# A change to a kernel

A Trainium2 kernel in Tile. Each change is traced through the code before it is run; then its result is given, and at the end why.

## The inputs

From the reference program:

~~~python
D_MODEL = 1024
BATCH = 1
SEQ = 1024
DEPTH = 1
D_MIX = D_MODEL
POOL_WIDTH = D_MIX // 4
POOL_WINDOWS = (2, 4, 8, 16)
N_POOL_GROUPS = len(POOL_WINDOWS)
POOL_GROUP_DIM = POOL_WIDTH // N_POOL_GROUPS
SSD_WIDTH = D_MIX - POOL_WIDTH
SSD_HEAD_DIM = 64
SSD_HEADS = SSD_WIDTH // SSD_HEAD_DIM
SSD_GROUPS = 4
SSD_HEADS_PER_GROUP = SSD_HEADS // SSD_GROUPS
SSD_STATE = 128
SSD_CONV = 4
SSD_CHUNK = 128
SSD_CONV_DIM = SSD_WIDTH + 2 * SSD_GROUPS * SSD_STATE
IN_PROJ_DIM = POOL_WIDTH + SSD_WIDTH + SSD_CONV_DIM + SSD_HEADS
N_EXPERT_GROUPS = 4
EXPERTS_PER_GROUP = 8
N_EXPERTS = N_EXPERT_GROUPS * EXPERTS_PER_GROUP
TOP_K = 2
EXPERT_FF = 512
MOE_BLOCK = 128
NORM_EPS = 1e-6
N_MIXERS = 4
HEAD_DIM = 64
N_Q_HEADS = D_MODEL // HEAD_DIM
N_KV_HEADS = 4
GQA_GROUP = N_Q_HEADS // N_KV_HEADS
ATTN_Q_DIM = N_Q_HEADS * HEAD_DIM
ATTN_KV_DIM = N_KV_HEADS * HEAD_DIM
ATTN_IN_DIM = ATTN_Q_DIM + 2 * ATTN_KV_DIM
SWA_WINDOW = 128
SWA_BLOCK = 128
MOBA_BLOCK = 256
def setup_inputs(seed=0):
    out = dict(first_inputs(seed))
    for name, value in second_inputs(seed + 1).items():
        if name != "x":
            out[name + "_2"] = value
    return out
def setup_inputs(seed=0):
    import zlib
    import numpy as np
    out = dict(_drawn_inputs(seed))
    spreads = {}
    factors = {'b_group': 6.06,
     'b_router': 4.984,
     'norm_mix_2': 5.799,
     'norm_ffn_2': 4.076,
     'swa_sinks_2': 31.464}
    for name, (base, spread) in spreads.items():
        noise = np.random.default_rng([zlib.crc32(name.encode()), seed]).standard_normal(out[name].shape)
        drawn = base * np.exp(spread * noise) if base else spread * noise
        out[name] = __import__('jax').numpy.asarray(drawn.astype(out[name].dtype))
    for name, factor in factors.items():
        out[name] = (out[name] * factor).astype(out[name].dtype)
    return out
~~~

## The kernel

This version passes the check below. Parts that the changes do not touch are left out, as marked.

~~~python
from contextlib import ExitStack
import numpy as _np
import concourse.bacc as _bacc
import concourse.bass as bass
import concourse.tile as _tile
from concourse import mybir
from concourse.masks import make_identity
F32 = mybir.dt.float32
F32R = mybir.dt.float32r
BF16 = mybir.dt.bfloat16
I32 = mybir.dt.int32
U32 = mybir.dt.uint32
# ... lines 13 to 15 left out
T = 1024
D = 1024
NT = 8
KC = 8
P = 128
EPS = 1e-6
def _view(ap, offset, dims):
    return bass.AP(tensor=ap.tensor, offset=ap.offset + offset, ap=dims)
class _K:
    def __init__(self, es, nc, tc, I, out, dump=None, stop=99):
        self.nc, self.tc, self.I, self.out = nc, tc, I, out
        self.dump = dump
# ... lines 28 to 30 left out
        self.slab = ent(tc.tile_pool(name="slab", bufs=1))
        self.small = ent(tc.tile_pool(name="small", bufs=2))
        self.psum = ent(tc.tile_pool(name="psum", bufs=1, space=bass.MemoryType.PSUM))
        self.acc_i = 0
    def S(self, i, shape=(P, 1024), dt=F32):
        return self.slab.tile(list(shape), dt, name=f"s{i}")
    def C(self, name, shape, dt=F32):
        return self.const.tile(list(shape), dt, name=name)
    def W(self, name, shape, dt=F32, bufs=None):
        if name == "hraw":
            bufs = 3
        return self.small.tile(list(shape), dt, name=name, bufs=bufs)
    def W1(self, name, shape, dt=F32):
        return self.small.tile(list(shape), dt, name=name, bufs=1)
    def bank(self, tag, shape=(P, 512), dt=F32):
        return self.psum.tile(list(shape), dt, name=tag)
    def acc(self, shape=(P, 512)):
        t = self.bank(f"a{self.acc_i % 3}", shape)
        self.acc_i += 1
        return t
    def constants(self):
        nc, I = self.nc, self.I
        cr = self.S(31, [8, P])
        nc.sync.dma_start(cr, I["c"].rearrange("a (b p) -> (a b) p", p=P))
        self.ident = self.C("ident", [P, P])
# ... lines 56 to 62 left out
        self.mhalf = self.C("mhalf", [P, 1])
# ... lines 64 to 89 left out
        self.sums, self.rr = self.C("sums", [P, 8, 2]), self.C("rr", [P, 8])
# ... lines 91 to 111 left out
    def vcol(self, name, j, n=1):
        b, r = self.vecs[name]
        o = 128 * b + r + j
        return self.vc[:, o:o + n]
    def x_and_ada(self):
        nc, I = self.nc, self.I
# ... lines 118 to 121 left out
        acc = [self.S(42), self.S(41)]
        pm = self.bank("t0")
        ring = (31, 32, 33, 34, 35, 36, 37, 38, 39, 40)
        raws = {}
# ... lines 126 to 146 left out
        def scale(k):
            c = self.cs[:, k:k + 1]
            sc = raws[k][1]
# ... lines 150 to 156 left out
        def norm(t):
            junk = self.S(29 + t % 2)
# ... lines 159 to 162 left out
        def turn(half, ks):
            for k in ks:
                pt = self.bank(("a0", "a1", "a2", "t2", "r0", "r1")[k % 6])
                for i in range(4):
                    nc.tensor.transpose(pt[:, i * P:(i + 1) * P], xt[4 * half + i][:, k * P:(k + 1) * P], self.ident)
                nc.scalar.activation(xT[k][:, half * 512:(half + 1) * 512], pt, AF.Copy)
# ... lines 169 to 195 left out
        sh, sc = self.modc[:, 0:8], self.modc[:, 8:16]
# ... lines 197 to 232 left out
    def rstd(self, ss, out, n):
        self.nc.vector.tensor_scalar(out, ss, 1.0 / n, EPS, op0=ALU.mult, op1=ALU.add)
        self.nc.gpsimd.tensor_tensor(out, out, self.mhalf[:out.shape[0]].to_broadcast(list(out.shape)), op=ALU.pow)
    def h_transposed(self, xn, t0, scale, hi, lo, ks=range(KC)):
        nc = self.nc
        for k in ks:
            pt = self.acc()
            for i in range(4):
                nc.tensor.transpose(pt[:, i * P:(i + 1) * P], xn[i][:, k * P:(k + 1) * P], self.ident)
            sl = slice(t0 * P, t0 * P + 512)
            nc.scalar.activation(hi[k][:, sl], pt, AF.Copy, scale=scale[:, k:k + 1])
            nc.vector.scalar_tensor_tensor(lo[k][:, sl], pt, scale[:, k:k + 1], hi[k][:, sl],
                                           op0=ALU.mult, op1=ALU.subtract)
    def w_tile(self, w, col, m, ring):
        nc = self.nc
        i = self.wi
        self.wi += 1
        raw = self.S(ring[0][i % len(ring[0])], [P, KC, m])
        nc.sync.dma_start(raw, w[:, :, col:col + m])
        hi = self.S(ring[1][i % len(ring[1])], [P, KC, m], F32R)
        lo = self.S(ring[2][i % len(ring[2])], [P, KC, m], F32R)
        nc.scalar.activation(hi, raw, AF.Copy)
        nc.vector.tensor_sub(lo, raw, hi)
        return hi, lo
    def proj_half(self, wt, m, hi, lo, h, evac):
        nc = self.nc
        wh, wl = wt
        ps = self.acc()
        for k in range(KC):
            for n, (a, b) in enumerate(((wh, hi), (wh, lo), (wl, hi))):
                nc.tensor.matmul(ps[:m], a[:, k, :], b[k][:, h * 512:(h + 1) * 512],
                                 start=(k == 0 and n == 0), stop=(k == KC - 1 and n == 2))
        evac(h, ps)
    def proj_T(self, wt, m, hi, lo, evac):
        nc = self.nc
        wh, wl = wt
        ps = [self.acc(), self.acc()]
# ... lines 270 to 276 left out
    def phase1(self):
        nc, I = self.nc, self.I
        self.wi = 0
        ring = ([16, 17], [18, 19], [20, 21])
        self.constants()
        xT = self.x_and_ada()
        hi, lo = [], []
# ... lines 284 to 395 left out
        x4 = self.W1("x4", [P, 1024])
        def ssd(p, c):
            cs = slice(c * P, (c + 1) * P)
            hs = slice(6 * p, 6 * p + 6)
            pt = self.bank("t0")
# ... lines 401 to 408 left out
            pr = [self.bank("r0"), self.bank("r1")]
# ... lines 410 to 474 left out
        def pool_windows(j):
            eng = nc.gpsimd
            src = uT[j]
            bufs = [self.S(33), self.S(34)]
            last = 2 * j + 1
            for lv in range(last + 1):
                sh = 1 << lv
                dst = bufs[lv % 2]
                pr = slice(64, P) if lv == last else slice(0, P)
                eng.tensor_tensor(dst[pr, sh:], src[pr, sh:], src[pr, :T - sh], op=ALU.add)
                eng.tensor_copy(dst[pr, :sh], src[pr, :sh])
                src = dst
            for h in range(2):
                pr = slice(64 * h, 64 * h + 64)
# ... lines 489 to 495 left out
        def pool_map(j, h):
            ps = self.acc()
            sl = slice(h * 512, h * 512 + 512)
            nc.tensor.matmul(ps, wp[j], uT[j][:, sl], start=True, stop=True)
            sc = self.vcol("pool_scale", j)
# ... lines 501 to 503 left out
        def gate(p, h):
            sl = slice(h * 512, h * 512 + 512)
# ... lines 506 to 508 left out
        def group_norm(p, h):
            sl = slice(h * 512, h * 512 + 512)
# ... lines 511 to 521 left out
            for jj in (0, 2, 1):
                j = 3 * p + jj
                ps = self.acc()
                for i in range(4):
                    src = rb[:, i, :] if jj == 1 else r2[:, i, jj // 2:jj // 2 + 1].to_broadcast([P, P])
# ... lines 527 to 529 left out
        def split_y(js, h):
            sl = slice(h * 512, h * 512 + 512)
# ... lines 532 to 566 left out
        ring = ([16, 17], [18, 19, 43], [20, 21, 44])
# ... lines 568 to 615 left out
    def w_rows(self, src, half, k, raw_slot, hi_slot, lo_slot):
# ... lines 617 to 619 left out
        hi = self.S(hi_slot, dt=F32R)
        lo = self.S(lo_slot, dt=F32R)
# ... lines 622 to 624 left out
    def out_weights(self, half, slots, raws):
        nc = self.nc
        w_out = self.I["w_out"].rearrange("a (k p) n -> (a p) k n", p=P)
        W = []
# ... lines 629 to 648 left out
    def phase2(self):
        nc, I = self.nc, self.I
        V = nc.vector
        def tile_half(t, half, W, g):
            ts_ = slice(t * P, (t + 1) * P)
            sl = slice(half * 512, half * 512 + 512)
# ... lines 655 to 661 left out
        self.x1 = []
# ... lines 663 to 673 left out
        for t in range(2, 8):
            tile_half(t, 0, self.W0, self.g1[0])
            if t == 5:
                W1 = self.out_weights(1, (23, 24, 25, 39, 29, 30, 40, 41), (16, 42))
# ... lines 678 to 687 left out
        with self.tc.manual_schedule(engines={E.DVE, E.Activation, E.Pool}):
# ... lines 689 to 695 left out
            def some(n):
                for _ in range(n):
# ... lines 698 to 701 left out
            mm(6, "t0")
# ... lines 703 to 712 left out
            for _ in self.route(6, 8):
                pass
            self.h2_rows(6, nc.gpsimd)
            self.h2_rows(7, nc.gpsimd)
            self.dispatch()
    def router_start(self):
# ... lines 719 to 725 stand in the diff
            n = 1
            for d in shape[1:]:
                n *= d
            i = next(i for i in range(len(arena)) if used[i] + n <= 1024)
            ap = arena[i][:shape[0], used[i]:used[i] + n]
            used[i] += n
            if len(shape) == 3:
                ap = ap.rearrange("p (a b) -> p a b", b=shape[2])
            if len(shape) == 4:
                ap = ap.rearrange("p (a b c) -> p a b c", b=shape[2], c=shape[3])
            return ap
        self.A = A
        io = A("io", [P, 64])
        nc.gpsimd.iota(io, pattern=[[1, 64]], base=0, channel_multiplier=0, allow_small_or_imprecise_dtypes=True)
        io128 = A("io128", [P, P])
        nc.gpsimd.iota(io128, pattern=[[1, P]], base=0, channel_multiplier=0, allow_small_or_imprecise_dtypes=True)
        strict = self.C("strict", [P, P], BF16)
        V.tensor_sub(strict, self.tri, self.ident)
        onesb = self.C("onesb", [P, P], BF16)
        V.memset(onesb, 1.0)
        vi = self.S(34, [P, 16], I32)
        nc.gpsimd.iota(vi, pattern=[[1, 2], [256, 8]], base=-2048, channel_multiplier=2)
# ... lines 748 to 754 stand in the diff
        io128b = A("io128b", [P, 64])
        nc.gpsimd.tensor_scalar(io128b, io, 128.0, None, op0=ALU.mult)
        rio = A("rio", [E_, 32])
        nc.gpsimd.tensor_scalar(rio, io[0:E_, 0:32], -1.0, 31.0, op0=ALU.mult, op1=ALU.add)
        nc.gpsimd.tensor_scalar(rio[:, 0:1], rio[:, 0:1], 65536.0, None, op0=ALU.add)
        capt, baset, t_ = A("capt", [E_, 32]), A("baset", [E_, 32]), A("lt", [E_, 32])
        i32 = io[0:E_, 0:32]
        G = nc.gpsimd
        G.tensor_scalar(capt, i32, -3.0, 112.0, op0=ALU.mult, op1=ALU.add)
        G.tensor_scalar(capt, capt, 32.0, None, op0=ALU.max)
        for last, add in self.STEPS:
            if last == 5:
                G.tensor_scalar(capt, capt, 128.0, None, op0=ALU.min)
            G.tensor_scalar(t_, i32, last + 0.5, float(add), op0=ALU.is_lt, op1=ALU.mult)
            G.tensor_add(capt, capt, t_)
        G.tensor_scalar(baset, i32, -1.0, 0.0, op0=ALU.add, op1=ALU.max)
        G.tensor_scalar(t_, baset, float(self.N3), None, op0=ALU.min)
        G.tensor_scalar(baset, baset, float(self.N2), None, op0=ALU.min)
        G.tensor_add(baset, baset, t_)
        G.tensor_add(baset, baset, i32)
        G.tensor_scalar(baset, baset, 128.0, None, op0=ALU.mult)
        zero = self.S(43 - 2, [P, 256], BF16) if False else A("zero", [P, P]).bitcast(BF16)
# ... lines 777 to 795 left out
    def logit_parts(self):
        nc = self.nc
        V = nc.vector
        hT, pl = {}, {}
        def sq(t, h):
            nc.scalar.activation(self.W("hraw", [P, 512]), self.x1[t][:, h * 512:(h + 1) * 512], AF.Square,
                                 accum_out=self.sums[:, t, h:h + 1])
# ... lines 803 to 806 left out
        def tr(t, h):
            if h == 0:
                hT[t] = self.S((28, 42)[t % 2], [P, 2, 512])
            pr = self.bank(f"r{h}")
# ... lines 811 to 819 left out
        def lg(t):
            V.scalar_tensor_tensor(self.lg[:, t, :], pl[t][:, 0:36], self.rr[:, t:t + 1], self.br,
                                   op0=ALU.mult, op1=ALU.add)
        return sq, tr, mm, stat, lg
    def logits(self, t):
# ... lines 825 to 830 left out
        mm(t, "t0")
        lg(t)
    def h2_rows(self, t, e):
        nc = self.nc
        r = self.rr[:, t:t + 1]
        h2 = self.S(26 + t % 2)
        if e is nc.vector:
            e.scalar_tensor_tensor(h2, self.x1[t], r, self.sc2b, op0=ALU.mult, op1=ALU.mult)
        else:
            nc.scalar.activation(h2, self.x1[t], AF.Copy, scale=r)
# ... lines 841 to 846 stand in the diff
        nc = self.nc
        V = nc.vector
        A = self.A
        io, _, strict, onesb, _, _, iom = self.rt[:7]
        zero = self.rt[-1]
        n = t1 - t0
        ts_ = slice(t0, t1)
        gl, el = self.lg[:, ts_, 0:4], self.lg[:, ts_, 4:36]
        oh, sb = self.oh, self.sb
        bc = lambda ap, m: ap[:, :, None].to_broadcast([P, n, m])
        row = lambda ap, m: ap[:, None, 0:m].to_broadcast([P, n, m])
        ix = A(f"ix{t0}", [P, n])
        def top1(src, m, oh, mx):
            V.tensor_reduce(mx, src, axis=AX.X, op=ALU.max)
            yield
            V.tensor_tensor(oh, src, bc(mx, m), op=ALU.is_ge)
# ... lines 863 to 865 left out
            V.tensor_reduce(ix, oh, axis=AX.X, op=ALU.min)
# ... lines 867 to 889 left out
    def dispatch(self):
        nc = self.nc
        V = nc.vector
        A = self.A
        io, io128, strict, onesb, val, ioc, iom, io128b, rio, capt, baset, zero = self.rt
        NB, NTAIL = self.NB, self.NTAIL
        NCOL = NB + NTAIL
        oh = self.oh
        E_ = 32
# ... lines 899 to 901 left out
        junk = A("junk", [E_, 32])
# ... lines 903 to 912 left out
        V.scalar_tensor_tensor(key, cnt, 32.0, rio, op0=ALU.mult, op1=ALU.add)
# ... lines 914 to 916 left out
        poh = A("poh", [E_, 32])
        V.tensor_scalar(poh, io[0:E_, 0:32], pos, None, op0=ALU.is_equal)
        rsum(cap, poh, capt)
        rsum(base, poh, baset)
        V.tensor_sub(over, cntc, cap)
        tl = A("tl", [E_, NTAIL + 1])
        nov = tl[:, NTAIL:]
        rsum(nov, over.to_broadcast([E_, 8]), io128b[0:E_, 0:8], ALU.is_gt)
        rows = self.bank("t0")
        def row_of(c, i):
            nc.tensor.transpose(rows[:, 32 * i:32 * i + 32], c.to_broadcast([E_, P]), id32)
            return rows[:, None, 32 * i:32 * i + 32].to_broadcast([P, 8, 32])
        pi = self.bank("a1")
        nc.tensor.matmul(pi[0:E_, 0:1], self.tri[0:E_, 0:E_], nov, start=True, stop=True)
        caprow, baserow = row_of(cap, 0), row_of(base, 1)
        V.scalar_tensor_tensor(shift, nov, 128.0, cap, op0=ALU.mult, op1=ALU.add)
        V.tensor_add(shift, shift, base)
        V.tensor_scalar(shift, shift, float(-NB * P), None, op0=ALU.add)
        V.scalar_tensor_tensor(shift, pi[0:E_, 0:1], 128.0, shift, op0=ALU.mult, op1=ALU.subtract)
        shiftrow = row_of(shift, 2)
        rk = A("rk", [P, 8, 32])
        self.hold_act = nc.scalar.activation(rk, self.pk[:, 0:256].rearrange("p (t e) -> p t e", e=32), AF.Copy)
        at, ov = A("at", [P, 8, 32]), A("ov", [P, 8, 32])
# ... lines 940 to 946 stand in the diff
        V.tensor_copy(self.ints[:, 0:32], pi[0:1, 64:96])
        V.tensor_copy(self.ints[:, 32:32 + NTAIL], tl[0:1, 0:NTAIL])
        V.tensor_copy(self.ints[:, 32 + NTAIL:], pi[0:1, 96 + NTAIL:97 + NTAIL])
        V.tensor_tensor(ov, ov, shiftrow, op=ALU.mult)
        V.tensor_tensor(at, at, ov, op=ALU.add)
        tmp = A("tmp", [P, 2, 8, 32])
        V.tensor_tensor(tmp, oh, at[:, None].to_broadcast([P, 2, 8, 32]), op=ALU.mult)
        row = A("row", [P, 16])
        V.tensor_reduce(row, tmp.rearrange("p k t e -> p (k t) e"), axis=AX.X, op=ALU.add)
        ri = A("ri", [P, 16]).bitcast(I32)
        plc, colr = A("plc", [P, 16]), A("colr", [P, 16])
        V.tensor_copy(ri, row)
        V.tensor_scalar(ri, ri, 127, None, op0=ALU.bitwise_and)
# ... lines 960 to 962 left out
        boh = self.S(15, [P, 16, NCOL])
        bv = self.S(41, [P, 16, NCOL], F32R)
        one = lambda e, q0, q1: e.tensor_tensor(
            soh[q0 // 8][:, q0 % 8:q0 % 8 + q1 - q0], io128[:, None, :].to_broadcast([P, q1 - q0, P]),
            plc[:, q0:q1, None].to_broadcast([P, q1 - q0, P]), op=ALU.is_equal)
        for q in range(6):
            nc.gpsimd.tensor_scalar(soh[0][:, q], io128, plc[:, q:q + 1], None, op0=ALU.is_equal)
        V.tensor_tensor(boh, io128b[:, None, 0:NCOL].to_broadcast([P, 16, NCOL]),
                        colr[:, :, None].to_broadcast([P, 16, NCOL]), op=ALU.is_equal)
        V.tensor_tensor(bv, boh, val[:, :, None].to_broadcast([P, 16, NCOL]), op=ALU.mult)
# ... lines 973 to 975 left out
        pt = self.bank("a0")
        qs = [0, 1, 2, 3, 4, 5, 8, 9, 10, 11, 12, 13, 14, 15, 6, 7]
        for i, q in enumerate(qs):
            nc.tensor.matmul(pt[:, 0:NCOL], soh[q // 8][:, q % 8], bv[:, q, :], start=(i == 0), stop=(i == 15))
        tf = A("tf", [P, NCOL])
# ... lines 981 to 988 stand in the diff
        for i in range(2):
            V.tensor_scalar(gi[:, i:i + 1], gi[:, i:i + 1], 6 - i, None, op0=ALU.logical_shift_right)
        V.tensor_copy(gf, gi)
        self.cut = {}
        c0 = NB - 16
        for i, (G, n) in enumerate(((2, self.N64), (4, self.N32))):
            self.cut[G] = c0
            c0 += n
        self.dstp = self.C("dstp", [P, 16], I32)
        self.gtp = self.C("gtp", [P, 16])
        dp = A("dp", [P, 16])
        def parts_of(src, bank):
            for G, n in ((2, self.N64), (4, self.N32)):
                c, M = self.cut[G], P // G
                o = c - (NB - 16)
                for g in range(G):
                    nc.tensor.matmul(bank[M * g:M * g + M, o:o + n], self.ident[0:M, 0:M], src[0:M, c:c + n],
                                     start=True, stop=True)
            return bank
        pd = parts_of(tf, self.bank("t1"))
        for i, (G, n) in enumerate(((2, self.N64), (4, self.N32))):
# ... lines 1010 to 1013 left out
    def gates(self):
        nc = self.nc
        V = nc.vector
        A = self.A
        soh, boh, parts_of = self.place
        NCOL = self.NB + self.NTAIL
# ... lines 1020 to 1024 left out
        V.tensor_tensor(gs, gl, bc(gmx, 4), op=ALU.subtract)
        nc.scalar.activation(gs, gs, AF.Exp)
        pg = A("pg", [P, 8])
        V.tensor_reduce(pg, gs, axis=AX.X, op=ALU.add)
# ... lines 1029 to 1052 left out
        V.tensor_copy(self.gtp, parts_of(self.gt, self.bank("t0"))[:, 0:16])
    N3, N2 = 1, 5
    N64, N32 = 10, 6
    NB = 32 + 1 + 5
    NTAIL = 20
# ... lines 1058 to 1060 left out
        for last, add in self.STEPS:
# ... lines 1062 to 1066 left out
    def phase4(self):
        nc, I = self.nc, self.I
        V = nc.vector
        w13 = I["w13"].rearrange("a e (k p) n -> (a e) k p n", p=P)
        w2 = I["w2"].rearrange("a e (k p) n -> (a e) k p n", p=P)
        self.g2b = self.W1("x4", [P, 1024])
        self.bcast_into(self.g2b, self.modc[:, 40:48])
# ... lines 1074 to 1083 stand in the diff
            self.pi += 1
            return [self.bank(t) for t in p]
        def rbank():
            self.ri += 1
            return self.bank(f"r{self.ri % 2}")
        pre = []
        def raw_weights(src):
            raw = self.S(self.raws[self.rawi % len(self.raws)])
            self.rawi += 1
            nc.sync.dma_start(raw, src)
            return raw
        def weights(src):
            raw = src if any(src is a for a in pre) else raw_weights(src)
# ... lines 1097 to 1099 left out
            lo = self.S(27 + i, dt=F32R)
            with ExitStack() as es:
                if self.spi <= 3:
                    es.enter_context(self.tc.issue_after(self.hold.ins))
                    es.enter_context(self.tc.issue_after(self.hold_act.ins))
# ... lines 1105 to 1110 stand in the diff
            nc.gpsimd.indirect_dma_start(
                out=x[0:n], out_offset=None, in_=self.h2d[:, :],
                in_offset=bass.IndirectOffsetOnAxis(ap=self.toki[0:n, b:b + 1], axis=0),
                bounds_check=T - 1, oob_is_err=False)
            return x
        def rows(b, n):
# ... lines 1117 to 1121 left out
            for h in range(2):
                pr = rbank()
                for k in range(4):
                    nc.tensor.transpose(pr[:, k * P:(k + 1) * P], x[:, (4 * h + k) * P:(4 * h + k + 1) * P], self.ident)
                nc.scalar.activation(xh[:, h], pr, AF.Copy)
                V.tensor_sub(xl[:, h], pr, xh[:, h])
            return xh, xl
        def up(bs, wsrc, n=None):
            xs = [rows(b, min(P, n - P * i) if n else P) for i, b in enumerate(bs)]
            ps = [pair() for b in bs]
            for k in range(KC):
                wh, wl = weights(wsrc(k))
# ... lines 1134 to 1146 left out
        def down(bs, acts, wsrc, last=False):
            at = []
            for act in acts:
                pt = rbank()
# ... lines 1151 to 1154 left out
                nc.scalar.activation(aT[:, 0], pt, AF.Copy)
                V.tensor_sub(aT[:, 1], pt, aT[:, 0])
                at.append(aT)
            ps = [pair() for b in bs]
            for k in range(4):
                wh, wl = weights(wsrc(k))
                s = slice(k * P, (k + 1) * P)
                for aT, pp in zip(at, ps):
                    for n, (a, w) in enumerate(((0, wh), (0, wl), (1, wh))):
# ... lines 1164 to 1166 left out
            for b, pp in zip(bs, ps):
                y = self.S(41 + self.yi % 2)
                self.yi += 1
                for h in range(2):
                    sl = slice(h * 512, (h + 1) * 512)
                    if last:
                        V.scalar_tensor_tensor(y[:, sl], pp[h], self.gt[:, b:b + 1], self.g2b[:, sl],
                                               op0=ALU.mult, op1=ALU.mult)
                    else:
# ... lines 1176 to 1184 stand in the diff
            xT = self.S(self.xring[0][self.xi % len(self.xring[0])], [P, 8, M])
            self.xi += 1
            pr = rbank()
            for k in range(8):
                nc.tensor.transpose(pr[:, k * M:(k + 1) * M], x[0:M, k * P:(k + 1) * P], self.ident[0:M, 0:M])
            nc.scalar.activation(xT, pr[:, 0:8 * M].rearrange("p (k m) -> p k m", m=M), AF.Copy)
            ps = pair()[0]
            for k in range(KC):
                w = raw_weights(wsrc(k)).rearrange("p (h g n) -> p h g n", h=2, g=G)
                for g in range(G):
                    nc.tensor.matmul(ps[M * g:M * g + M, 0:N], xT[:, k, :], w[:, :, g, :],
                                     start=(k == 0), stop=(k == 7))
            act = self.W("hraw", [P, 512])[:, 0:N // 2]
# ... lines 1198 to 1200 left out
        def down_small(b, act, G, wsrc):
            M, N = P // G, D // G
            nch = N // 256
            pt = rbank()
            for c in range(nch):
                nc.tensor.transpose(pt[:, c * P:(c + 1) * P], act[:, c * P:(c + 1) * P], self.ident)
            aT = self.S(self.aring[self.ai % len(self.aring)], [P, nch, P])
            self.ai += 1
            nc.scalar.activation(aT, pt[:, 0:nch * P].rearrange("p (c n) -> p c n", n=P), AF.Copy)
            ps = pair()[0]
            for k in range(4):
                w = raw_weights(wsrc(k))
                j = (k // nch) * M
                for g in range(G):
                    nc.tensor.matmul(ps[M * g:M * g + M, 0:N], aT[:, k % nch, j:j + M], w[:, g * N:(g + 1) * N],
                                     start=(k == 0), stop=(k == 3))
            y = self.S(41 + self.yi % 2)[:, 0:N]
            self.yi += 1
            j = b - (self.NB - 16)
            for g in range(G):
# ... lines 1221 to 1230 stand in the diff
        order = [0, 16, 6, 17, 7, 18, 2, 26, 8, 19, 1, 27, 20, 9, 21, 28, 3, 22, 10, 23, 4, 24, 11, 29, 5, 25, 12,
                 30, 13, 14, 15, 31]
        prev = None
        for pi, p in enumerate(order):
# ... lines 1235 to 1239 left out
            else:
                ep = nc.values_load(self.ints[0:1, p:p + 1], engines=ES, min_val=0, max_val=31)
                s13 = lambda k, ep=ep: w13[bass.ds(ep, 1), k].rearrange("a p n -> (a p) n")
                s2 = lambda k, ep=ep: w2[bass.ds(ep, 1), k].rearrange("a p n -> (a p) n")
            if p < 16:
                acts = up(bs, s13, n)
                step = lambda bs=bs, acts=acts, s2=s2, pi=pi: down(bs, acts, s2, last=pi >= 30)
            else:
                G = 2 if p < 16 + self.N64 else 4
                act = up_small(bs[0], n, G, s13)
                step = lambda b=bs[0], act=act, G=G, s2=s2: down_small(b, act, G, s2)
            if p == 0:
                with self.tc.issue_after(self.hold.ins):
                    self.gates()
            if prev is not None:
                prev()
            prev = step
        prev()
# ... lines 1258 to 1264 stand in the diff
        nov = nc.values_load(self.ints[0:1, 32 + NTAIL:], min_val=0, max_val=NTAIL)
        with ExitStack() as es:
            for j in range(NTAIL):
                es.enter_context(self.tc.If(nov > j))
                bs = [self.NB + j]
                ej = nc.values_load(self.ints[0:1, 32 + j:33 + j], engines=ES, min_val=0, max_val=31)
                acts = up(bs, lambda k: w13[bass.ds(ej, 1), k].rearrange("a p n -> (a p) n"))
                down(bs, acts, lambda k: w2[bass.ds(ej, 1), k].rearrange("a p n -> (a p) n"))
    def norm_rows(self, x, dst, w=None):
        nc = self.nc
        ss = self.W("ss", [P, 2])
        junk = self.W("hraw", [P, 512])
        for h in range(2):
            nc.scalar.activation(junk, x[:, h * 512:(h + 1) * 512], AF.Square, accum_out=ss[:, h:h + 1])
        r = self.W("rs", [P, 1])
        nc.vector.tensor_add(r, ss[:, 0:1], ss[:, 1:2])
        self.rstd(r, r, D)
# ... lines 1282 to 1284 left out
            nc.vector.scalar_tensor_tensor(dst, x, r, w, op0=ALU.mult, op1=ALU.mult)
    def row_dma(self, name, slot):
        dst = self.S(slot)
        self.nc.sync.dma_start(dst, _view(self.I[name], 0, [[0, P], [1, D]]))
# ... lines 1289 to 1380 stand in the diff
        for t in range(8):
            ts_ = slice(t * P, (t + 1) * P)
            ps = self.acc()
            for k in range(8):
                wh, wl = wv[k // 4]
# ... lines 1386 to 1400 stand in the diff
        oh = [self.S(b, [P, 8, P], F32R) for b in range(8)]
        ol = [self.S(8 + b, [P, 8, P], F32R) for b in range(8)]
        SB = (("a0", "a1"), ("r0", "r1"))
        def scores(idx):
            b, kv = divmod(idx, 4)
            qs = slice(b * P, (b + 1) * P)
# ... lines 1407 to 1413 stand in the diff
                    i = 2 * g2 + e
                    h = 4 * kv + i
                    pr = slice(64 * (h % 2), 64 * (h % 2) + 64)
                    nc.tensor.matmul(ps[:, 256 * e:256 * e + nk], qT[h // 2][pr, qs],
                                     kd[kv][pr, b * P - 128 + k0:(b + 1) * P], start=True, stop=True)
                    V.tensor_tensor_reduce(out=sc[:, i, 0:nk], in0=ps[:, 256 * e:256 * e + nk],
                                           in1=bias[kv][:, i, k0:256], scale=1.0, scalar=sink[:, h:h + 1],
                                           op0=ALU.add, op1=ALU.max, accum_out=m[:, i:i + 1])
            nm = self.W("anm", [P, 4])
            V.tensor_scalar(nm, m, -1.0, None, op0=ALU.mult)
            es = self.W("aes", [P, 4])
            V.tensor_sub(es, sink[:, 4 * kv:4 * kv + 4], m)
            den = self.W("aden", [P, 4])
            for i in range(4):
                nc.scalar.activation(sc[:, i, 0:nk], sc[:, i, 0:nk], AF.Exp, bias=nm[:, i:i + 1],
                                     accum_out=den[:, i:i + 1])
# ... lines 1430 to 1432 left out
            nc.gpsimd.tensor_tensor(sc[:, :, 0:nk], sc[:, :, 0:nk], den[:, :, None].to_broadcast([P, 4, nk]),
                                    op=ALU.mult)
            return sc
        def turn(idx, sc):
            out = []
            for kt in range(2 if idx >= 4 else 1):
                pt = self.bank(f"t{kt}", [P, 4, P])
                for i in range(4):
                    nc.tensor.transpose(pt[:, (i % 2) * 2 + i // 2, :], sc[:, i, kt * P:(kt + 1) * P], self.ident)
                pT = self.W(("m", "hraw")[kt], [P, 4, P])
                if kt == 0:
                    nc.scalar.activation(pT, pt, AF.Copy)
                else:
                    V.tensor_copy(pT, pt)
                out.append(pT)
            return out
# ... lines 1449 to 1459 left out
        sc, tp = {}, {}
        AHEAD = 3
        for idx in range(32 + AHEAD):
# ... lines 1463 to 1469 left out
        W = [self.w_rows(w_out[:, k, :], 0, k, [42, 39][k % 2], 23 + k, [32, 33, 34, 35, 36, 37, 38, 31][k])
             for k in range(8)]
        for t in range(8):
# ... lines 1473 to 1478 left out
            for h in range(2):
                sl = slice(h * 512, h * 512 + 512)
                V.tensor_add(x[t][:, sl], x[t][:, sl], ps[h])
    def phase6(self):
        nc, I = self.nc, self.I
        V = nc.vector
        x = self.x1
        FF = 22
        hi = [self.S(k, dt=F32R) for k in range(8)]
        lo = [self.S(8 + k, dt=F32R) for k in range(8)]
        for half in range(2):
            xn = []
# ... lines 1491 to 1496 left out
        ring = ([16, 39], [40, 41], [42, 31])
# ... lines 1498 to 1501 left out
        def up(j):
# ... lines 1503 to 1507 left out
            def evac(h, ps):
                sl = slice(h * 512, (h + 1) * 512)
# ... lines 1510 to 1522 left out
        def down(js, last):
            for t in range(8):
                ts_ = slice(t * P, (t + 1) * P)
# ... lines 1526 to 1531 left out
                for h in range(2):
                    sl = slice(h * 512, h * 512 + 512)
# ... lines 1534 to 1552 left out
def _build(nc, tc, I, out, dump=None, stop=99):
# ... lines 1554 to 1570 left out
    I = {n: nc.dram_tensor(n, a.shape, mybir.dt.from_np(a.dtype), kind="ExternalInput").ap() for n, a in arrays.items()}
# ... lines 1572 to 1582 left out
~~~

## The check

Each version is built for the chip and then run in the instruction-level simulator with its race detector on. The run must end, and the outputs must be finite and agree with the reference within bounds. A version can fail by a data race, a semaphore race, a deadlock, NaN or inf, wrong values, a read of memory that it has not written, or a refusal by the build. The simulator fills memory that was never written with NaN and refuses most reads of bytes that still belong to an earlier tile. Tile gives a tile its slot at its first write; tiles of one tag take their slots in the order in which the code first writes them, while other ready work may be reordered; a deadlock over slots is found when the kernel is built.

## Change 1, to the kernel above

~~~diff
--- before.py
+++ after.py
@@ -719,7 +719,7 @@
         nc, I, tc = self.nc, self.I, self.tc
         V = nc.vector
         self.h2d = tc.dram_tile([T, D], F32, name="h2d")
-        self.ybuf = tc.dram_tile([2 * T, D], F32, name="ybuf")
+        self.x2d = tc.dram_tile([T + P, D], F32, name="x2d")
         arena = [self.S(i) for i in (31, 32, 35, 36)]
         used = [0] * len(arena)
         def A(name, shape):
@@ -748,7 +748,7 @@
         val = A("val", [P, 16])
         V.tensor_copy(val, vi)
         E_ = 32
-        ioc = A("ioc", [E_, 1])
+        ioc = A("ioc", [P, 1])
         nc.gpsimd.iota(ioc, pattern=[[0, 1]], base=0, channel_multiplier=1, allow_small_or_imprecise_dtypes=True)
         iom = A("iom", [P, 32])
         nc.gpsimd.tensor_scalar(iom, io[:, 0:32], -100.0, None, op0=ALU.add)
@@ -841,6 +841,7 @@
             e.tensor_mul(h2, h2, self.sc2b)
         e.tensor_add(h2, h2, self.sh2b)
         nc.sync.dma_start(self.h2d[t * P:(t + 1) * P, :], h2)
+        nc.sync.dma_start(self.x2d[t * P:(t + 1) * P, :], self.x1[t])
         if self.dump and "h2" in self.dump:
             nc.sync.dma_start(self.dump["h2"][t * P:(t + 1) * P, :], h2)
     def route(self, t0, t1):
@@ -940,7 +941,7 @@
         V.tensor_tensor(ov, rk, caprow, op=ALU.is_ge)
         V.tensor_tensor(at, rk, baserow, op=ALU.add)
         V.tensor_scalar(tl[:, 0:NTAIL], io[0:E_, 0:NTAIL], pi[0:E_, 0:1], None, op0=ALU.is_ge)
-        nc.tensor.matmul(pi[0:1, 64:96], ioc, poh, start=True, stop=True)
+        nc.tensor.matmul(pi[0:1, 64:96], ioc[0:E_], poh, start=True, stop=True)
         nc.tensor.matmul(pi[0:1, 96:96 + NTAIL + 1], self.ones[0:E_, 0:1], tl, start=True, stop=True)
         self.ints = self.C("ints", [1, 32 + NTAIL + 1], I32)
         V.tensor_scalar(tl[0:1, 0:NTAIL], pi[0:1, 96:96 + NTAIL], 31.0, None, op0=ALU.min)
@@ -981,8 +982,13 @@
         V.tensor_scalar(tf, pt[:, 0:NCOL], 2048.0, None, op0=ALU.add)
         self.dsti = self.C("dsti", [P, NCOL], I32)
         self.toki = self.C("toki", [P, NCOL], I32)
+        V.tensor_copy(self.toki, tf)
+        self.hold = V.tensor_scalar(self.toki, self.toki, 1, None, op0=ALU.logical_shift_right)
+        tp = A("tp", [P, NCOL])
+        V.tensor_copy(tf, self.toki)
+        V.tensor_scalar(tp, tf, float(T), ioc, op0=ALU.is_ge, op1=ALU.mult)
+        V.tensor_add(tf, tf, tp)
         V.tensor_copy(self.dsti, tf)
-        self.hold = V.tensor_scalar(self.toki, self.dsti, 1, None, op0=ALU.logical_shift_right)
         gi = self.C("gi", [P, 2], I32)
         gf = self.C("gf", [P, 2])
         nc.gpsimd.iota(gi, pattern=[[0, 2]], base=0, channel_multiplier=1)
@@ -1074,10 +1080,11 @@
         xg = [self.S(39 + i) for i in range(2)]
         for x in xg:
             nc.gpsimd.memset(x, 0.0)
+        nc.sync.dma_start(self.x2d[T:, :], xg[0])
         self.rawi = self.spi = self.xi = self.gi = self.ai = self.yi = self.pi = self.ri = 0
         self.xring = ((31, 32, 33), (35, 36, 37))
         self.aring = (14, 15, 16)
-        self.raws = tuple(range(14)) + (30, 26, 38, 34)
+        self.raws = tuple(range(14)) + (30, 26, 38, 34) + (18, 19, 20, 21, 43, 44, 17, 22)
         PAIRS = (("a0", "a1"), ("a2", "t0"), ("t1", "t2"))
         def pair():
             p = PAIRS[self.pi % 3]
@@ -1105,6 +1112,9 @@
                 nc.scalar.activation(hi, raw, AF.Copy)
                 V.tensor_sub(lo, raw, hi)
             return hi, lo
+        def scatter(out, idx, y, n):
+            nc.gpsimd.indirect_dma_start(out=out, out_offset=bass.IndirectOffsetOnAxis(ap=idx, axis=0), in_=y,
+                                         in_offset=None, bounds_check=n - 1, oob_is_err=True, compute_op=ALU.add)
         def gather(b, n):
             x = xg[self.gi % len(xg)]
             self.gi += 1
@@ -1176,9 +1186,7 @@
                         nc.scalar.activation(y[:, sl], pp[h], AF.Copy, scale=self.gt[:, b:b + 1])
                 if not last:
                     nc.gpsimd.tensor_mul(y, y, self.g2b)
-                nc.gpsimd.indirect_dma_start(
-                    out=self.ybuf[:, :], out_offset=bass.IndirectOffsetOnAxis(ap=self.dsti[:, b:b + 1], axis=0),
-                    in_=y, in_offset=None, bounds_check=2 * T - 1, oob_is_err=False)
+                scatter(self.x2d[:, :], self.dsti[:, b:b + 1], y, T + P)
         def up_small(b, n, G, wsrc):
             M, N = P // G, D // G
             x = gather(b, n)
@@ -1221,10 +1229,7 @@
                 m = slice(M * g, M * g + M)
                 V.scalar_tensor_tensor(y[m], ps[m, 0:N], self.gtp[m, j:j + 1], self.g2b[m, g * N:(g + 1) * N],
                                        op0=ALU.mult, op1=ALU.mult)
-            nc.gpsimd.indirect_dma_start(
-                out=self.ybuf.rearrange("t (g n) -> (t g) n", g=G),
-                out_offset=bass.IndirectOffsetOnAxis(ap=self.dstp[:, j:j + 1], axis=0),
-                in_=y, in_offset=None, bounds_check=2 * T * G - 1, oob_is_err=False)
+            scatter(self.x2d.rearrange("t (g n) -> (t g) n", g=G), self.dstp[:, j:j + 1], y, (T + P) * G)
         ES = [mybir.EngineType.SP]
         caps = [1] + [3] * self.N3 + [2] * (self.N2 - self.N3) + [1] * (31 - self.N2)
         first = [sum(caps[:p]) for p in range(32)]
@@ -1258,7 +1263,7 @@
         self.fw = self.row_dma("final_norm_w", 32)
         self.qkv = I["swa_w_in_2"].rearrange("a (k p) n -> (a p) k n", p=P)
         self.wi = 0
-        self.qw = [self.w_tile(self.qkv, j * P, P, ([16, 39], [34, 36], [38, 31])) for j in range(2)]
+        self.qw = [self.w_tile(self.qkv, j * P, P, ([16, 39], [34, 36, 41], [38, 31, 42])) for j in range(2)]
         self.xring, self.aring, self.raws = ((33,), (35,)), (14, 15), tuple(range(14))
         del xg[0]
         NTAIL = self.NTAIL
@@ -1289,92 +1294,121 @@
         return dst
     def phase5(self):
         nc, I = self.nc, self.I
-        V = nc.vector
-        x = self.x1
+        V, G = nc.vector, nc.gpsimd
         fw = self.fw
-        yv = self.ybuf.rearrange("(t p k) n -> t p k n", p=P, k=2)
-        ring = ([16, 39], [40, 41], [42, 31])
         w = self.qkv
-        nmix = self.vcol("norm_mix_2", 0, 8)
-        yslots = (0, 1, 2, 3, 4, 5, 6, 7, 8, 9, 33, 35, 37, 40, 41, 42)
-        ys = []
+        ring = ([16, 39], [34, 36, 41], [38, 31, 42])
+        fm = self.C("fm", [P, 8])
+        G.tensor_mul(fm, self.vcol("norm_mix_2", 0, 8), self.vcol("final_norm_w", 0, 8))
+        x = []
         for t in range(8):
-            ys.append([self.S(yslots[2 * t + e]) for e in range(2)])
-            for e in range(2):
-                nc.sync.dma_start(ys[t][e], yv[t, :, e, :])
-        xn = [self.S(23 + t) for t in range(8)]
-        sums = self.sums
-        def combine(t):
-            ya, yb = ys[t]
-            if t in (3, 5, 7):
-                nc.gpsimd.tensor_add(ya, ya, yb)
-            else:
-                V.tensor_add(x[t], x[t], yb)
-            V.tensor_add(x[t], x[t], ya)
-        def squares(t):
-            z = xn[t]
-            V.tensor_mul(z, x[t], fw)
-            junk = self.W("hraw", [P, 1024], BF16)
-            nc.scalar.activation(junk, x[t], AF.Square, accum_out=sums[:, t, 0:1])
-            nc.scalar.activation(junk, z, AF.Square, accum_out=sums[:, t, 1:2])
-        rr = self.rr
-        def root(t):
-            r = rr[:, t:t + 1]
-            V.scalar_tensor_tensor(r, sums[:, t, 0:1], EPS, sums[:, t, 1:2], op0=ALU.mult, op1=ALU.add)
-            V.tensor_scalar(r, r, 1.0 / D, EPS * EPS, op0=ALU.mult, op1=ALU.add)
-            nc.gpsimd.tensor_tensor(r, r, self.mhalf, op=ALU.pow)
-        def first_block_out(t):
-            r1 = self.W("cr1", [P, 1])
-            self.rstd(sums[:, t, 0:1], r1, D)
-            V.scalar_tensor_tensor(x[t], x[t], r1, fw, op0=ALU.mult, op1=ALU.mult)
-            if self.dump and "xb" in self.dump:
-                nc.sync.dma_start(self.dump["xb"][t * P:(t + 1) * P, :], x[t])
-        qT = {0: self.S(33), 1: self.S(35)}
-        def q_evac(j):
-            return lambda h, ps: nc.scalar.activation(qT[j][:, h * 512:(h + 1) * 512], ps, AF.Copy, scale=0.125)
+            x.append(self.S((18, 19, 20, 21, 43, 44, 17, 22)[t]))
+            nc.sync.dma_start(x[t], self.x2d[t * P:(t + 1) * P, :])
+        self.x1 = x
+        qw = self.qw + [self.w_tile(w, 2 * P, P, ring)]
         hi = [self.S(k, dt=F32R) for k in range(8)]
         lo = [self.S(8 + k, dt=F32R) for k in range(8)]
+        z = [self.S(23 + t) for t in range(8)]
+        rrow = self.W1("x4", [P, 1024])
+        sums, rr = self.sums, self.rr
+        qT = {j: self.S((33, 35, 37, 40)[j]) for j in range(4)}
+        def q_evac(j):
+            return lambda h, ps: V.tensor_mul(qT[j][:, h * 512:(h + 1) * 512], ps, rrow[:, h * 512:(h + 1) * 512])
+        def turn(t, ks, banks):
+            for k in ks:
+                nc.tensor.transpose(banks[k][:, (t % 4) * P:(t % 4 + 1) * P], x[t][:, k * P:(k + 1) * P], self.ident)
+        def split(h, k, banks):
+            sl = slice(h * 512, h * 512 + 512)
+            nc.scalar.activation(hi[k][:, sl], banks[k], AF.Copy, scale=fm[:, k:k + 1])
+            V.scalar_tensor_tensor(lo[k][:, sl], banks[k], fm[:, k:k + 1], hi[k][:, sl],
+                                   op0=ALU.mult, op1=ALU.subtract)
+        def square(t, src, i):
+            junk = self.W("hraw", [P, 1024], BF16)
+            nc.scalar.activation(junk, src[t], AF.Square, accum_out=sums[:, t, i:i + 1])
+        def scaled(t, e):
+            e.tensor_mul(z[t], x[t], fw)
+        def root(h):
+            ts_ = slice(4 * h, 4 * h + 4)
+            r = rr[:, ts_]
+            V.scalar_tensor_tensor(r, sums[:, ts_, 0], EPS, sums[:, ts_, 1], op0=ALU.mult, op1=ALU.add)
+            V.tensor_scalar(r, r, 1.0 / D, EPS * EPS, op0=ALU.mult, op1=ALU.add)
+            G.tensor_tensor(r, r, self.mhalf.to_broadcast([P, 4]), op=ALU.pow)
+        def root_row(h):
+            pt = self.bank("t0")
+            for i in range(4):
+                nc.tensor.transpose(pt[:, i * P:(i + 1) * P], rr[:, 4 * h + i:4 * h + i + 1].to_broadcast([P, P]),
+                                    self.ident)
+            nc.scalar.activation(rrow[:, h * 512:(h + 1) * 512], pt, AF.Copy, scale=0.125)
+        def first_block_out(h):
+            r1 = self.W("cr1", [P, 4])
+            self.rstd(sums[:, 4 * h:4 * h + 4, 0], r1, D)
+            for i in range(4):
+                t = 4 * h + i
+                V.tensor_scalar(x[t], z[t], r1[:, i:i + 1], None, op0=ALU.mult)
+                if self.dump and "xb" in self.dump:
+                    nc.sync.dma_start(self.dump["xb"][t * P:(t + 1) * P, :], x[t])
         E = mybir.EngineType
         with self.tc.manual_schedule(engines={E.DVE, E.Activation, E.Pool}):
-            for s in range(10):
-                if s < 8:
-                    combine(s)
-                if 1 <= s <= 8:
-                    root(s - 1)
-                if s < 8:
-                    squares(s)
-                if s >= 2:
-                    nc.scalar.activation(xn[s - 2], xn[s - 2], AF.Copy, scale=rr[:, s - 2:s - 1])
-                if s in (7, 8):
-                    self.h_transposed(xn[0:4], 0, nmix, hi, lo, range(4 * (s - 7), 4 * (s - 6)))
-            for j in range(2):
-                self.proj_half(self.qw[j], P, hi, lo, 0, q_evac(j))
-            self.h_transposed(xn[4:8], 4, nmix, hi, lo)
-            for j in range(2):
-                self.proj_half(self.qw[j], P, hi, lo, 1, q_evac(j))
-            for t in range(8):
-                first_block_out(t)
-        for j in range(2, 8):
-            qT[j] = self.S(23 + j)
+            b0 = [self.acc() for _ in range(3)] + [self.bank(n) for n in ("t0", "t1", "t2", "r0", "r1")]
+            for t in range(4):
+                turn(t, range(8), b0)
+                scaled(t, G if t == 1 else V)
+                square(t, x, 0)
+                if t != 1:
+                    square(t, z, 1)
+                if t == 2:
+                    square(1, z, 1)
+            for k in range(8):
+                split(0, k, b0)
+                if k == 2:
+                    root(0)
+            self.proj_half(qw[0], P, hi, lo, 0, q_evac(0))
+            b1 = [self.bank(n) for n in ("t0", "t1", "t2", "r0", "r1")]
+            for t in range(4, 8):
+                turn(t, range(5), b1)
+                scaled(t, G if t in (4, 6) else V)
+                square(t, x, 0)
+            root_row(0)
+            self.proj_half(qw[1], P, hi, lo, 0, q_evac(1))
+            for k in range(5):
+                split(1, k, b1)
+            self.proj_half(qw[2], P, hi, lo, 0, q_evac(2))
+            b1 += [self.bank(n) for n in ("t0", "t1", "t2")]
+            for t in range(4, 8):
+                turn(t, range(5, 8), b1)
+            for k in range(5, 8):
+                split(1, k, b1)
+            for t in range(4, 8):
+                square(t, z, 1)
+            root(1)
+            root_row(1)
+            for j in range(3):
+                self.proj_half(qw[j], P, hi, lo, 1, q_evac(j))
+            first_block_out(0)
+            first_block_out(1)
+        for j in range(3, 8):
+            if j > 3:
+                qT[j] = self.S(19 + j)
             self.proj_T(self.w_tile(w, j * P, P, ring), P, hi, lo, q_evac(j))
-        kd = [self.S(i) for i in (34, 36, 23, 24)]
+        kd = [self.S(i) for i in (27, 28, 29, 30)]
         for j in range(2):
             def evac(h, ps):
                 sl = slice(h * 512, (h + 1) * 512)
                 for e in range(2):
                     pr = slice(64 * e, 64 * e + 64)
-                    nc.scalar.activation(kd[2 * j + e][pr, sl], ps[pr], AF.Copy)
+                    V.scalar_tensor_tensor(kd[2 * j + e][pr, sl], ps[pr], 8.0, rrow[pr, sl], op0=ALU.mult,
+                                           op1=ALU.mult)
             self.proj_T(self.w_tile(w, 1024 + j * P, P, ring), P, hi, lo, evac)
             for e in range(2):
                 nc.gpsimd.dma_start(kd[2 * j + e][64 * (1 - e):64 * (1 - e) + 64, :],
                                     kd[2 * j + e][64 * e:64 * e + 64, :])
-        vs = [self.S(37 + i, [P, 4, 256]) for i in range(2)]
+        vs = [self.S(i, [P, 4, 256]) for i in (32, 41)]
         wv = []
         for k in range(2):
             raw = self.S([16, 39][k], [P, 4, 256])
             nc.sync.dma_start(raw, w[:, 4 * k:4 * k + 4, 1280:1536])
-            wh = self.S([40, 41][k], [P, 4, 256], F32R)
-            wl = self.S([42, 31][k], [P, 4, 256], F32R)
+            wh = self.S([36, 34][k], [P, 4, 256], F32R)
+            wl = self.S([31, 38][k], [P, 4, 256], F32R)
             nc.scalar.activation(wh, raw, AF.Copy)
             V.tensor_sub(wl, raw, wh)
             wv.append((wh, wl))
@@ -1386,15 +1420,15 @@
                 for n, (a, b) in enumerate(((hi, wh), (hi, wl), (lo, wh))):
                     nc.tensor.matmul(ps[:, 0:256], a[k][:, ts_], b[:, k % 4, :],
                                      start=(k == 0 and n == 0), stop=(k == 7 and n == 2))
-            nc.scalar.activation(vs[t // 4][:, t % 4, :], ps[:, 0:256], AF.Copy)
-        sl44 = self.S(42, [P, 3, 256])
+            nc.scalar.activation(vs[t // 4][:, t % 4, :], ps[:, 0:256], AF.Copy, scale=rr[:, t:t + 1])
+        sl44 = self.W("m", [P, 3, 256])
         nd, mk, m2 = (sl44[:, i, :] for i in range(3))
         nc.gpsimd.iota(nd, pattern=[[1, 256]], base=-128, channel_multiplier=-1, allow_small_or_imprecise_dtypes=True)
         V.tensor_scalar(mk, nd, 0.5, None, op0=ALU.is_lt)
         V.tensor_scalar(m2, nd, -127.5, None, op0=ALU.is_ge)
         V.tensor_mul(mk, mk, m2)
         V.tensor_scalar(mk, mk, -1.0, 1e30, op0=ALU.add, op1=ALU.mult)
-        bias = [self.S([16, 39, 40, 41][i], [P, 4, 256]) for i in range(4)]
+        bias = [self.S(i, [P, 4, 256]) for i in (16, 39, 42)] + [self.W1("x4", [P, 4, 256])]
         for h in range(16):
             V.scalar_tensor_tensor(bias[h // 4][:, h % 4, :], nd, 2.0 ** (-(h + 1) / 2.0), mk, op0=ALU.mult, op1=ALU.add)
         sink = self.sink
@@ -1407,7 +1441,7 @@
             k0 = 0 if b else 128
             nk = 256 - k0
             m = self.W("am", [P, 4])
-            sc = self.W1("x4", [P, 4, 256]) if idx % 4 == 3 else self.S((31, 32, 42)[idx % 4], [P, 4, 256])
+            sc = self.S((31, 38, 34, 36)[idx % 4], [P, 4, 256])
             for g2 in range(2):
                 ps = self.bank(SB[idx % 2][g2])
                 for e in range(2):
~~~

### Trace

1. Hunks in order.
- `ybuf` [2T, D] becomes `x2d` [1152, D].
- `ioc` grows to [128, 1]; the matmul takes `ioc[0:E_]`.
- `h2_rows` also stores `x1[t]` into `x2d`.
- `dsti` now holds the token, plus the partition number for empty entries; new arena tile `tp` [128, 58].
- Phase 4: `x2d[T:]` zeroed from `xg[0]`; `raws` gains slots 18, 19, 20, 21, 43, 44, 17, 22.
- Both scatters become accumulating, `oob_is_err=True`.
- `qw` rings become three deep (34, 36, 41 / 38, 31, 42).
- Phase 5 head rewritten under `manual_schedule`: banks `b0`, `b1`, `rrow` on tag `x4`, `z` in s23 to s30, `qT` in s33, 35, 37, 40.
- Later slots move: `kd`, `vs`, `wv`, `sl44`, `bias`, `sc`.

2. Indices. `vi` is -2048 + 2p + 256t + k, so `tf` is 2·token + k for a filled entry and 2048 for an empty one. After the shift `toki` is the token or 1024. `tp = (tf >= 1024) * ioc` turns an empty entry on partition p into 1024 + p, at most 1151, which equals `bounds_check = T + P - 1`. Each column holds distinct rows. The use of `tf` for `dstp` (lines 1010 to 1013) is left out. `ioc` is an fp32 [128, 1] pointer scalar in SBUF, legal on DVE.

3. Is all of `x2d` written before an accumulate reads it? Rows 0 to 1023 come from `h2_rows`; calls for t = 6, 7 are printed, the others are left out. Rows 1024 to 1151 come from `xg[0]`, after `memset(x, 0.0)`. The scatter is issued from GpSimd, where the Trainium skill's "DMA: Bandwidth & Descriptors" puts accumulation. It also warns that overlapping accumulates lose updates. All scatters write the one `dram_tile` `x2d`, which Tile tracks as write after write, as it tracked `ybuf` before the phase 5 loads.

4. Slots 18 to 22, 43, 44, 17 join `raws`. Phase 5 reloads `x` into exactly those slots, so they held `x1`. The last printed reads of `x1` are `sq` and `h2_rows`, before phase 4. `self.x1 = x` hands the new tiles to phase 6. The tail resets `raws` to `range(14)`.

5. `qw` in phase 4: i = 0 takes 16/34/38, i = 1 takes 39/36/31. The tail uses `xring` 33/35, `aring` 14/15, and `y` in 41/42; none of these holds `qw`. In phase 5, `w_tile` with i = 2 takes 16/41/42, whose earlier tiles are finished. No clash.

6. First half of the manual block. `b0` is three `acc` banks plus t0, t1, t2, r0, r1, all eight. `turn(t, range(8), b0)` for t = 0..3 fills columns 0:512 of each. `split(0, k, b0)` reads them on ACT, then DVE. `root(0)` after k = 2 writes `rr[:, 0:4]` from `sums[:, 0:4, 0]` and `sums[:, 0:4, 1]`; the square of `z[1]` is written at t == 2, before it. So far each read has its writer.

7. Who writes `rrow` before its first read? `rrow = self.W1("x4", [P, 1024])` is written only in `root_row`: `activation(rrow[:, h*512:(h+1)*512], pt, AF.Copy, scale=0.125)`. The code order after the splits is:
- `self.proj_half(qw[0], P, hi, lo, 0, q_evac(0))`
- `b1 = [...]`, loop t = 4..7
- `root_row(0)`
`proj_half` ends with `evac(h, ps)`, here `V.tensor_mul(qT[0][:, 0:512], ps, rrow[:, 0:512])`. That read is traced before `root_row(0)`. No line writes the new tile earlier. Tile builds dependencies from access history in trace order, so the multiply has no producer, and the later write counts as write after read. The slot of tag `x4` (bufs=1) is given at the first write; its previous tile is `g2b` of phase 4. The multiply therefore reads a tile without a write and without a slot of its own, on every schedule. At run time those bytes would still be `g2b`'s.

8. Banks around `root_row(0)`. `b1[0] = self.bank("t0")` is first written by `turn(4, range(5), b1)`. `root_row(0)` then asks for `pt = self.bank("t0")`, a later tile of the same tag in a pool with `bufs=1`. `pt` can take t0 only when `b1[0]` is released. The readers of `b1[0]` are `split(1, 0, b1)`: an ACT activation and a DVE `scalar_tensor_tensor`. Both are written after `root_row(0)` and after `proj_half(qw[1], ...)`.

9. Can the order of step 8 be resolved? The chain is:
- the ACT copy `pt` → `rrow[:, 0:512]` needs the four transposes into `pt`;
- those transposes need slot t0, so the release of `b1[0]`;
- the release needs the ACT read in `split(1, 0, b1)`;
- on ACT that read stands after the copy in `root_row(0)`.
Without a fixed order ACT could run the split first. The block runs under `manual_schedule(engines={E.DVE, E.Activation, E.Pool})`, which by its name holds ACT to the written order, and the Trainium skill's "PSUM — Partial Sum Buffer" states that the ScalarE and VectorE queues are strict FIFO. The chain then closes on itself.

10. A second loop runs through DVE. `q_evac(1)` at h = 0 reads `rrow[:, 0:512]`, written by `root_row(0)`. It precedes the DVE half of `split(1, 0, b1)`, which the release of `b1[0]` also needs. PE being free to reorder breaks neither loop, since both run through the fixed engines. The exact meaning of `manual_schedule` is not printed; the loops hold if it fixes order.

11. Rest of the block. The added tiles on t0, t1, t2 are written by `turn(t, range(5, 8), b1)` and read by `split(1, 5..7)` before `root_row(1)` takes t0; that order is sound. `root(1)` follows all eight squares. `first_block_out` overwrites `x[t]` from `z[t]` after the last transposes.

12. Later slots. `qT[3]` is s40, free of `xg[1]` after the tail; `qT[4..7]` take s23 to s26 and `kd` s27 to s30, after `z` is read. The ring continues at i = 3 with 39/34/38 after `qw[0]`'s last use. `vs` takes s32 (`fw`, finished) and s41, whose last ring tile is i = 8. `bias[3]` takes `x4` after the `kd` evacuations read `rrow`. `sc` cycles 31, 38, 34, 36, freed by `wv`. The factor 8.0 cancels the 0.125 in `rrow` for keys, and `vs` gets `rr[:, t]` per token partition. `sl44` on tag `m` is 3 KiB per partition; the space total cannot be formed from the printed lines.

13. Weighing. Two faults stand in the manual block. The slot cycle on t0 (steps 8 to 10) is one that the build finds, before any instruction runs. The read of `rrow` ahead of its write (step 7) holds on every schedule, but the simulator meets it only after a successful build; the builder might also refuse it while tracing, which is not shown. The deadlock is expected first, the unwritten read second should the schedule prove able to reorder.

Verdict before the run: it deadlocks (chance of passing: 3 in 100).

### Result

The version deadlocked.

~~~text
DeadlockException: Deadlock detected!
Tile s39_14225 (needed by I-14226, InstDMACopy from kernel.py::251) is waiting for a slot of tag 's39' (without tag= or offset=, a tile's tag is its name) of pool 'slab' (bufs=1); all of that tag's slots are held by s39_14107.
Tile s34_14109 (needed by I-14111, InstActivation from kernel.py::254) is waiting for a slot of tag 's34' (without tag= or offset=, a tile's tag is its name) of pool 'slab' (bufs=1); all of that tag's slots are held by s34_9767.
Tile s16_14284 (needed by I-14285, InstDMACopy from kernel.py::251) is waiting for a slot of tag 's16' (without tag= or offset=, a tile's tag is its name) of pool 'slab' (bufs=1); all of that tag's slots are held by s16_14166.
Tile s36_14168 (needed by I-14170, InstActivation from kernel.py::254) is waiting for a slot of tag 's36' (without tag= or offset=, a tile's tag is its name) of pool 'slab' (bufs=1); all of that tag's slots are held by s36_9773.
Tile t0_13908 (needed by I-13909, InstMatmult from kernel.py::1339) is waiting for a slot of tag 't0' (without tag= or offset=, a tile's tag is its name) of pool 'psum' (bufs=1); all of that tag's slots are held by t0_13871.
Tile t1_13977 (needed by I-13980, InstMatmult from kernel.py::1319) is waiting for a slot of tag 't1' (without tag= or offset=, a tile's tag is its name) of pool 'psum' (bufs=1); all of that tag's slots are held by t1_13872.
Tile t2_13978 (needed by I-13981, InstMatmult from kernel.py::1319) is waiting for a slot of tag 't2' (without tag= or offset=, a tile's tag is its name) of pool 'psum' (bufs=1); all of that tag's slots are held by t2_13873.
If the tiles on a line above must be live at the same time, raise bufs= for their tag or give some of them another tag.
  line 1607, in kernel: with _tile.TileContext(nc, schedule_with_timeline_sim=True) as tc:
~~~

## Trying a fix

Steps 8 and 9 found it: `t0_13908` is `pt` of `root_row(0)`, held out by `t0_13871`, which is `b1[0]`. The t1, t2 and slab lines follow from the stall. Tracing `root_row(0)` before `proj_half(qw[0], ...)` and `b1` also cures step 7's unwritten `rrow`.

~~~diff
--- before.py
+++ after.py
@@ -1363,4 +1363,5 @@
                 if k == 2:
                     root(0)
+            root_row(0)
             self.proj_half(qw[0], P, hi, lo, 0, q_evac(0))
             b1 = [self.bank(n) for n in ("t0", "t1", "t2", "r0", "r1")]
@@ -1369,5 +1370,4 @@
                 scaled(t, G if t in (4, 6) else V)
                 square(t, x, 0)
-            root_row(0)
             self.proj_half(qw[1], P, hi, lo, 0, q_evac(1))
             for k in range(5):
~~~

After `split(0, 3, b0)` bank t0 is free for `pt`, and the ACT copy frees it before `b1[0]` is written. `rrow[:, 0:512]` then has its producer before `q_evac(0)`, and `root(0)` precedes its transposes. Bank and slot counts are unchanged. The remaining risk is what the deadlock hid: the left-out lines on `dstp`, the accumulating scatters and the numerics. None shows a fault in print, so a pass is likely. Chance of passing: 80 in 100.

The patched version passed the check.

The run confirms that one move of `root_row(0)` clears the build and the check, though the patched version was not run on a chip. It cures both orders at once, so neither half was tested alone. The transposes of `x[4]` to `x[7]` into t0 now wait for the copy of `root_row(0)`. Leaving t0 out of the first `b1` could mend the slot loop too, but not step 7.

## Why change 1 failed

With bufs=1, a later tile of a tag gets its slot only after every access to the earlier one; on an engine held to the written order, no such access may stand behind an instruction that depends on the later tile, directly or through other instructions. The message and `manual_schedule` give the rule. Before the change, `h_transposed` read each bank before its tag came round again. A second rule covers `rrow`: its write must be traced before its first read.

On a chip. The build stops while the instructions are being ordered, so no program exists and nothing reaches a chip.

The trace in hindsight. The verdict before the run was right. Steps 8 and 9 decided it. The result settles step 10's doubt: the scheduler did not run the split ahead, which agrees with `manual_schedule` fixing the order. It also settles step 13's doubt: the builder did not refuse the early read of `rrow` first. That second fault, step 7's, is absent from the patched version; how it would fail alone is not run. Steps 2 and 3 rested on left-out lines, step 4's "so they held `x1`" was an inference, and step 12 formed no space total; the patched version passed with those parts unchanged.

To carry over. When a change adds or moves a `bank()` call inside a `manual_schedule` block, list the tiles of that bufs=1 tag in write order. Check that every access to the earlier tile precedes, on each fixed engine, any instruction that depends on the later tile. Check also that the first write of each new tile is traced before its first read.
